# A change to a kernel

A Trainium2 kernel in Tile. Each change is traced through the code before it is run; then its result is given, and at the end why.

## The inputs

From the reference program:

~~~python
D_MODEL = 1024
BATCH = 1
SEQ = 1024
DEPTH = 2
GRID_W = 64
CTX_LEN = 256
N_EVEN = (DEPTH + 1) // 2
N_ODD = DEPTH // 2
EPS = 1e-6
GLA_HEADS = 4
GLA_KEY_W = D_MODEL // 2
GLA_VAL_W = D_MODEL
GLA_KEY_DIM = GLA_KEY_W // GLA_HEADS
GLA_VAL_DIM = GLA_VAL_W // GLA_HEADS
GLA_GATE_RANK = 16
GLA_GATE_NORM = 16.0
HG_DIM = 128
HG_W = D_MODEL
HG_HEADS = HG_W // HG_DIM
LIN_CHUNK = 32
ATT_HEAD_DIM = 64
ATT_Q_HEADS = D_MODEL // ATT_HEAD_DIM
ATT_KV_HEADS = ATT_Q_HEADS // 4
ATT_GROUP = ATT_Q_HEADS // ATT_KV_HEADS
ATT_Q_W = ATT_Q_HEADS * ATT_HEAD_DIM
ATT_KV_W = ATT_KV_HEADS * ATT_HEAD_DIM
WINDOW = 128
ATT_BLOCK = 128
ROPE_BASE = 10000.0
NEG_INF = -1e30
S5_W = D_MODEL
S5_GROUP_CH = 16
S5_GROUPS = S5_W // S5_GROUP_CH
S5_STATE = 64
EV_SPLITS = (GLA_KEY_W, GLA_KEY_W, GLA_VAL_W, 2 * GLA_GATE_RANK, GLA_VAL_W, HG_W, 2 * HG_W, HG_W, HG_W)
EV_IN_W = sum(EV_SPLITS)
EV_OUT_W = GLA_VAL_W + HG_W
OD_SPLITS = (ATT_Q_W, ATT_KV_W, ATT_KV_W, ATT_Q_W, S5_W, S5_W)
~~~

The reference program's inputs, by name, type and shape:

~~~text
x: float32 [1, 1024, 1024]
c: float32 [1, 1024]
ctx: float32 [1, 256, 1024]
c_ctx: float32 [1024]
ada_w: float32 [2, 1024, 3072]
ada_b: float32 [2, 3072]
norm_g: float32 [2, 1024]
final_norm_g: float32 [1024]
ev_w_in: float32 [1, 1024, 8224]
ev_w_out: float32 [1, 2048, 1024]
gla_gk_w: float32 [1, 2, 16, 512]
gla_gk_b: float32 [1, 2, 512]
gla_norm_g: float32 [1, 256]
hgrn_lb_raw: float32 [2, 2, 1024]
hgrn_norm_g: float32 [1, 128]
od_w_in: float32 [1, 1024, 4608]
od_w_out: float32 [1, 2048, 1024]
attn_sink: float32 [1, 16]
s5_lambda_re: float32 [1, 2, 64, 64]
s5_lambda_im: float32 [1, 2, 64, 64]
s5_log_dt: float32 [1, 2, 64]
s5_b_re: float32 [1, 64, 64, 16]
s5_b_im: float32 [1, 64, 64, 16]
s5_c_re: float32 [1, 64, 16, 64]
s5_c_im: float32 [1, 64, 16, 64]
s5_d: float32 [1, 64, 16]
s5_glu_w: float32 [1, 1024, 2048]
~~~

## The kernel

This version passes the check below. Parts that the changes do not touch are left out, as marked.

~~~python
import math
from contextlib import ExitStack
import numpy as np
import concourse.bass as bass
import concourse.tile as tile
from concourse import mybir
F32 = mybir.dt.float32
F32R = mybir.dt.float32r
I32 = mybir.dt.int32
BF16 = mybir.dt.bfloat16
AF = mybir.ActivationFunctionType
OP = mybir.AluOpType
# ... lines 13 to 20 left out
V_NG, V_AB, V_GKB, V_GLAG, V_HGG, V_LB, V_N = 0, 16, 64, 72, 74, 75, 107
C_ID, C_MF, C_MB, C_SC, C_ONE, C_HPI, C_S4, C_N = 0, 128, 256, 384, 384 + 650, 384 + 651, 384 + 652, 384 + 654
def advance(gen):
    try:
        next(gen)
# ... lines 26 to 28 left out
def weave(main, side, nm, ns):
    done = i = 0
    for _ in main:
        i += 1
        while done * nm < ns * i:
            if not advance(side):
                break
            done += 1
    while advance(side):
        pass
class Body:
    def __init__(self, tc, A, stop=None, dump=None):
        self.tc, self.A, self.nc = tc, A, tc.nc
        self.stop, self.dump = stop, dump or {}
        nc = self.nc
        self.V, self.S, self.G, self.T = nc.vector, nc.scalar, nc.gpsimd, nc.tensor
    def split(self, hi, lo, src):
        self.S.activation(hi, src, AF.Copy)
        self.V.tensor_tensor(lo, src, hi.bitcast(F32), op=OP.subtract)
    def mm3(self, ps, sh, sl, mh, ml, first, last):
        T = self.T
        T.matmul(ps, sh, mh, start=first, stop=False)
        T.matmul(ps, sh, ml, start=False, stop=False)
        T.matmul(ps, sl, mh, start=False, stop=last)
    def bank(self, tag, bufs=1, n=512):
        pool = self.pmm if tag == "mm" else self.psum
        return pool.tile([128, n], F32, name=tag, tag=tag, bufs=bufs)
    def h_tiles(self, pool, ci):
        c0, n = CHUNKS[ci]
        return [pool.tile([128, 8, n], F32R, name=f"h{x}{ci}") for x in "hl"] + [c0, n]
    def rstd(self, pool, ss, n, inv):
        V = self.V
        v = pool.tile([128, 3, NB], F32, name="rs", tag="rs", bufs=2)
        a, b, r = (v[:, i, :n] for i in range(3))
        V.tensor_scalar(a, ss, inv, EPS, op0=OP.mult, op1=OP.add)
        V.tensor_scalar(b.bitcast(I32), a.bitcast(I32), 1, None, op0=OP.logical_shift_right)
        V.tensor_scalar(r.bitcast(I32), b.bitcast(I32), -1.0, float(0x5F3759DF), op0=OP.mult, op1=OP.add)
        for _ in range(3):
            V.tensor_tensor(b, r, r, op=OP.mult)
            V.scalar_tensor_tensor(b, b, -0.5, a, op0=OP.mult, op1=OP.mult)
# ... lines 69 to 82 stand in the diff
                self.load(j)
                h = self.pool.tile([128, 1024], F32R, name="whi", tag="whi", bufs=self.hl_b)
# ... lines 85 to 96 stand in the diff
            for a in range(n):
                self.cut(j + a)
            out = [self.hls.pop(j + a) for a in range(n)]
            for a in range(n):
                self.hls[j + a] = None
# ... lines 102 to 111 stand in the diff
            ps = self.bank("mm", 2)
            for ko in range(8):
# ... lines 114 to 121 stand in the diff
        first = True
        for hh, hl, c0, n in hs:
            for o in range(0, n, 128):
                ps = self.bank("mm", 2)
                for ko in range(8):
                    wh, wl = us[ko // 4]
                    w = slice((ko % 4) * 256, (ko % 4) * 256 + 256)
# ... lines 129 to 148 stand in the diff
    def g_ada(self, l, pool, groups):
        V, S, T = self.V, self.S, self.T
        self.ada[l] = self.perm.tile([128, 3, 8, 2], F32, name=f"ada{l}")
        for gi in groups:
            for half in range(2):
                ps = self.bank("o", 2)
                for q in range(4):
                    w = pool.tile([128, 2, 512], F32, name="adaw", tag="adaw", bufs=4)
                    self.nc.sync.dma_start(w, self.A["adaw"][l, gi, half, :, 2 * q:2 * q + 2])
                    wh, wl = (pool.tile([128, 2, 512], F32R, name=f"ada{x}", tag=f"ada{x}", bufs=3) for x in "hl")
                    self.split(wh, wl, w)
                    for k in range(2):
                        ko = 2 * q + k
                        T.matmul(ps[0:4], self.sc4[:, ko], wh[:, k], start=ko == 0, stop=False)
                        T.matmul(ps[0:4], self.sc4[:, ko], wl[:, k], start=False, stop=ko == 7)
                    yield
                row = pool.tile([4, 512], F32, name="adar", tag="adar", bufs=2)
                S.activation(row, ps[0:4], AF.Copy)
                pc = self.bank("y")
                for fb in range(4):
                    T.matmul(pc[:, fb * 2:fb * 2 + 2], row[:, fb * 128:fb * 128 + 128], self.sum4, start=True, stop=True)
                b = self.vecs[:, V_AB + l * 24 + gi * 8 + half * 4:][:, :4]
                V.tensor_tensor(self.ada[l][:, gi, half * 4:half * 4 + 4, :],
                                pc[:, :8].rearrange("p (a b) -> p a b", b=2),
# ... lines 173 to 189 stand in the diff
        V.tensor_scalar(m, self.ada[l][:, 1], 1.0, None, op0=OP.add)
        V.tensor_tensor(m, m, self.vecs[:, V_NG + l * 8:][:, :8][:, :, None].to_broadcast([128, 8, 2]), op=OP.mult)
        self.mod[l] = m
    def gate_bc(self, pool, l, who, name):
        T = self.T
        g = pool.tile([128, 1024], F32, name=name)
        for h in range(2):
            ps = self.bank("mm", 2)
            for fb in range(4):
                T.matmul(ps[:, fb * 128:fb * 128 + 128],
                         self.ada[l][:, 2, h * 4 + fb, who:who + 1].to_broadcast([128, 128]), self.ident,
                         start=True, stop=True)
            self.S.activation(g[:, h * 512:h * 512 + 512], ps, AF.Copy)
        return g
    def norm_group(self, l, pool, xs, ctx, hh, hl, o=0):
        V, S, T = self.V, self.S, self.T
# ... lines 206 to 214 left out
        for f in range(8):
            ps = self.bank("o", 2)
# ... lines 217 to 219 left out
            V.tensor_scalar(t[:, :n * 128], ps[:, :n * 128], self.mod[l][:, f, who:who + 1],
                            self.ada[l][:, 0, f, who:who + 1], op0=OP.mult, op1=OP.add)
            self.split(hh[:, f, o:o + n * 128], hl[:, f, o:o + n * 128], t[:, :n * 128])
    def hgrn_lb(self):
        V, S = self.V, self.S
        raw = self.vecs[:, V_LB:V_LB + 32].rearrange("p (d i h) -> p d i h", d=2, i=2)
        t = self.perm.tile([128, 2, 8], F32, name="lbt")
        V.tensor_tensor(t, raw[:, :, 0], raw[:, :, 1], op=OP.subtract)
        S.activation(t, t, AF.Tanh, scale=0.5)
# ... lines 229 to 231 left out
        V.tensor_scalar(self.lbb, t, 0.25, 0.75, op0=OP.mult, op1=OP.add)
    def heads(self):
        return [("g", h) for h in range(4)] + [("h", h) for h in range(8)]
    def rt(self, name, bufs, shape=(128, 1280), dt=F32):
        return self.rec.tile(list(shape), dt, name=name, tag=name, bufs=bufs)
    def new_kf(self, s):
        if s >= 4 and s % 2 == 0:
            return self.hgp.tile([128, 1280], F32, name="kx", tag="kx", bufs=1)
        return self.rt("kf", 1)
    def g_in(self, s):
        V, S, st = self.V, self.S, self.st
        kind, h = self.heads()[s]
        H = self.hd[s] = {}
        H["q"] = self.rt("q", 2)
        sc = 128 ** -0.5 if kind == "g" else 1.0
        def ev_q(ps, c0, n):
            S.activation(H["q"][:, c0:c0 + n], ps, AF.Copy, scale=sc)
        yield from self.g_fm(st, self.hs, ev_q)
        if kind == "g":
            H["kb"] = self.rt("kb", 2)
            def ev_k(ps, c0, n):
                V.tensor_copy(H["kb"][:, c0:c0 + n], ps)
            yield from self.g_fm(st, self.hs, ev_k)
        else:
            for d, nm in ((0, "kf"), (1, "kb")):
                H[nm] = self.rt("kb", 2) if d else self.new_kf(s)
                def ev_z(ps, c0, n, nm=nm):
                    S.activation(H[nm][:, c0:c0 + n], ps, AF.Tanh, scale=0.5)
                yield from self.g_fm(st, self.hs, ev_z)
    def g_v(self, s):
        kind, h = self.heads()[s]
        if kind == "h" and h % 2:
            self.hd[s]["v"] = [t[:, 128:256] for t in self.vt]
            return
        self.vt = []
        def ev(ps, b):
            t = self.rt("v", 10, (128, 256))
            self.V.tensor_copy(t, ps)
            self.vt.append(t)
        yield from self.g_tm(self.st, self.hs, ev)
        self.hd[s]["v"] = self.vt if kind == "g" else [t[:, :128] for t in self.vt]
    def g_alr(self):
        V, S = self.V, self.S
        self.lr = self.glap.tile([96, 1280], F32R, name="lr")
        def ev(ps, c0, n):
            hi = self.rt("gt", 3, (128, 512), F32R)[:96]
            S.activation(hi[:, :n], ps[:96], AF.Copy)
            V.tensor_copy(self.lr[:, c0:c0 + n], ps[:96])
            V.tensor_tensor(self.lr[32:64, c0:c0 + n], ps[32:64], hi[32:64, :n].bitcast(F32), op=OP.subtract)
        yield from self.g_fm(self.st, self.hs, ev)
    def load_gk(self, h):
# ... lines 283 to 289 stand in the diff
        V, S = self.V, self.S
        kind, h = self.heads()[s]
        H = self.hd[s]
        c0 = half * 640
        if kind == "h":
            t = H["kf" if d == 0 else "kb"][:, c0:c0 + 640]
# ... lines 296 to 298 left out
        b = self.vecs[:, V_GKB + d * 4 + h:][:, :1]
        for o in (0, 320):
            ps = self.bank("y")
            self.T.matmul(ps[:, :320], self.gk[:, d, :], self.lr[:, c0 + o:c0 + o + 320],
                          start=True, stop=True)
            e = self.glap.tile([128, 320], F32, name="lse", tag="lse", bufs=2)
# ... lines 305 to 310 left out
    def g_prep(self, s):
        V, S, G = self.V, self.S, self.G
# ... lines 313 to 316 left out
        H["qf"] = self.rt("qf", 1)
        if kind == "g":
            H["kf"] = self.new_kf(s)
        H["sc"] = {}
        if kind == "g":
            self.load_gk(h)
        for half in range(2):
            cs_ = slice(half * 640, half * 640 + 640)
            for d in range(2):
                nm = "kf" if d == 0 else "kb"
                gp = self.rt("tmp", 4, (128, 10, 65))
                G.memset(gp[:, :, 0:1], 0.0)
                self.prep_gate(s, d, half, gp)
                cs = self.rt("tmp", 4, (128, 10, 65))
# ... lines 331 to 334 left out
                sc = self.rt("sc", 5, (128, 5, 8))
                H["sc"][half, d] = sc
                V.tensor_copy(sc[:, :, 0], m[:, :, 0])
                V.tensor_tensor(sc[:, :, 1], m[:, :, 1], t[:, :, 0], op=OP.add)
                V.tensor_tensor(sc[:, :, 3], t[:, :, 1], m[:, :, 1], op=OP.subtract)
                V.tensor_tensor(sc[:, :, 7], t[:, :, 0], m[:, :, 0], op=OP.subtract)
                V.tensor_tensor(sc[:, :, 2], sc[:, :, 7], t[:, :, 1], op=OP.add)
                V.tensor_tensor(sc[:, :, 6], t[:, :, 0], t[:, :, 1], op=OP.add)
                V.tensor_tensor(sc[:, :, 4 + d], sc[:, :, 7], m[:, :, 1], op=OP.add)
                G.memset(sc[:, :, 5 - d], 0.0)
                S.activation(sc, sc, AF.Exp, scale=es)
                dd = self.rt("tmp", 4, (128, 10, 64))
                V.tensor_tensor(dd, cs[:, :, 1 - d:65 - d], cs[:, :, 32:33].to_broadcast([128, 10, 64]),
                                op=OP.subtract)
                ep = self.rt("tmp", 4, (128, 640))
# ... lines 350 to 358 left out
                    V.tensor_tensor(H[nm][:, cs_], H["kb"][:, cs_], ddf, op=OP.mult)
                yield
    def g_rec(self, s):
        V, S, G, T = self.V, self.S, self.G, self.T
# ... lines 363 to 378 left out
        def stage_a(i):
            bl = (i, BWD[i])
            b = i
            ko = [scaled("ko", k1, d, b, 4, V, 3) for d in range(2)]
# ... lines 383 to 391 left out
            if kt:
                pk = self.bank("kt")
                for d in range(2):
                    T.transpose(pk[:, d * 128:d * 128 + 128], kt[d], self.ident)
                ktT = self.rt("ktT", 2, (128, 256))
                S.activation(ktT, pk[:, :256], AF.Copy)
# ... lines 398 to 402 left out
            at = self.rt("at", 2, (128, 128))
            G.tensor_tensor(at, af, ab, op=OP.add)
            return bl, q2, ktT, at
        def stage_b(i, bl, q2, ktT, at):
            for d in range(2):
                b = bl[d]
                mms = []
                if d == 0:
                    mms.append((at, v[b]))
                if i:
                    mms.append((q2[d], state[d]))
                if mms:
                    ps = self.bank("o", 2)
                    for j, (l, r) in enumerate(mms):
                        T.matmul(ps[:, :dv], l, r, start=j == 0, stop=j == len(mms) - 1)
                    if H["o"][b] is None:
                        H["o"][b] = self.rt("o", 10, (128, 256))[:, :dv]
                        S.activation(H["o"][b], ps[:, :dv], AF.Copy)
# ... lines 421 to 425 left out
                if i < NB - 1:
                    pst = self.bank("st")
                    T.matmul(pst[:, :dv], ktT[:, d * 128:d * 128 + 128], v[b], start=True, stop=True)
                    new = self.rt(f"S{d}", 2, (128, 256))[:, :dv]
                    if i == 0:
                        V.tensor_copy(new, pst[:, :dv])
                    else:
                        V.scalar_tensor_tensor(new, state[d], scal(d, b, 6, 7), pst[:, :dv], op0=OP.mult, op1=OP.add)
                    state[d] = new
            for b in sorted(seen):
                junk = self.rt("junk", 1, (128, 256))
# ... lines 437 to 440 left out
        yield
        for i in range(NB):
# ... lines 443 to 445 left out
            yield
        H["rstd"] = self.rstd(self.rec, H["ss"], NB, 1.0 / dv)
    def gate_tile(self, ps, n):
        t = self.rt("gt", 3, (128, 512))
# ... lines 450 to 452 left out
    def gate_out(self, s, f, t, c0, n):
        V, T = self.V, self.T
# ... lines 455 to 457 left out
        py = self.bank("y")
        for j in range(n // 128):
            b = c0 // 128 + j
            on = self.rt("on", 3, (128, 128))
            V.tensor_scalar(on, H["o"][b][:, f * 128:f * 128 + 128], H["rstd"][:, b:b + 1], None, op0=OP.mult)
            T.transpose(py[:, j * 128:j * 128 + 128], on, self.ident)
        V.scalar_tensor_tensor(t[:, :n], py[:, :n], g, t[:, :n], op0=OP.mult, op1=OP.mult)
        self.nc.sync.dma_start(self.yT0[h * 2 + f if kind == "g" else 8 + h, :, c0:c0 + n], t[:, :n])
    def g_gate(self, s):
        for f in range(2 if s < 4 else 1):
# ... lines 468 to 475 stand in the diff
        def ins(s):
            k, h = hs[s]
            return [(k, h, x) for x in (("q", "k") if k == "g" else ("q", "ff", "fb"))]
# ... lines 479 to 490 stand in the diff
        self.hd = {}
        left, right, gl = ExitStack(), ExitStack(), ExitStack()
# ... lines 493 to 499 stand in the diff
            grp = ((0, 1), (2, 3, 4, 5), (6, 7, 8, 9))
            xs = {}
            def ld(gi):
                for b in grp[gi]:
                    xs[b] = sp.tile([128, 1024], F32, name="xin", tag="xin", bufs=NB)
                    nc.sync.dma_start(xs[b], self.xrow(b))
            ld(0)
            for _ in self.g_ada(0, sp, (1, 0)):
                pass
            self.st.load(0)
            ld(1)
            self.st.load(1)
            ld(2)
            for gi in range(3):
                self.norm_group(0, sp, [xs[b] for b in grp[gi]], gi == 0, *self.hs[gi][:2])
        self.rec = right.enter_context(tc.tile_pool(name="rec", bufs=1, side="right", reuse_waits="tile"))
        self.glap = gl.enter_context(tc.tile_pool(name="gla", bufs=1, side="right", reuse_waits="tile"))
        self.attb = []
        for i in range(2):
            pr = [self.rt(f"att{i}{d}", 1, (128, 128)) for d in range(2)]
# ... lines 520 to 548 stand in the diff
        for _ in self.g_fm(self.st, self.hs, ev):
            pass
        left.close()
        rec = self.g_rec(11)
        def fin():
            yield from rec
            for t, c0, n in last:
                self.gate_out(11, 0, t, c0, n)
                yield
            right.close()
        self.out0(fin())
    def out0(self, side):
        nc, tc, A = self.nc, self.tc, self.A
        self.x1p = self.dram.tile([1280, 1024], F32, name="x1p")
        self.right = ExitStack()
        with tc.tile_pool(name="ow", bufs=1, reuse_waits="tile") as wp:
            gl = self.gate_bc(wp, 0, 0, "gbl")
            gc = self.gate_bc(wp, 0, 1, "gbc")
# ... lines 567 to 570 left out
            weave(self.g_out(A["wo0"], self.yT0, 0, range(NB), gates, self.xrow, part, wp), side, 20, 14)
# ... lines 572 to 575 left out
            self.hs = [self.h_tiles(h1c, 0), self.h_tiles(h1l, 1), self.h_tiles(h1l, 2)]
            xs = {}
            def full(b, x):
# ... lines 579 to 581 left out
                if b % 2:
                    ci = 0 if b < 2 else (1 if b < 6 else 2)
                    self.norm_group(1, wp, [xs.pop(b - 1), xs.pop(b)], b < 2, *self.hs[ci][:2],
                                    o=((b - 1) * 128 - CHUNKS[ci][0]))
            for _ in self.g_out(A["wo0"], self.yT0, 8, range(NB), gates,
                                lambda b: self.x1p[b * 128:b * 128 + 128], full, wp):
                pass
    def xrow(self, b):
        A = self.A
        return A["ctx"][b * 128:b * 128 + 128] if b < 2 else A["x"][(b - 2) * 128:(b - 1) * 128]
    def g_out(self, w, yT, k0, blocks, gates, xsrc, xdst, wp, yo=0, xb=4):
        nc, V, S = self.nc, self.V, self.S
        wt = []
        for k in range(8):
            raw = wp.tile([128, 1024], F32, name="oraw", tag="xr", bufs=xb)
            nc.sync.dma_start(raw, w[k0 + k])
            h = wp.tile([128, 1024], F32R, name="owh", tag="owh", bufs=8)
            lo = wp.tile([128, 1024], F32R, name="owl", tag="owl", bufs=8)
            self.split(h, lo, raw)
            wt.append((h, lo))
        for b in blocks:
            raw = wp.tile([128, 8, 128], F32, name="yraw", tag="yraw", bufs=1)
            nc.sync.dma_start(raw, yT[k0:k0 + 8, :, b * 128 - yo:b * 128 - yo + 128].rearrange("k p t -> p k t"))
            h = wp.tile([128, 8, 128], F32R, name="yh", tag="yh", bufs=2)
            lo = wp.tile([128, 8, 128], F32R, name="yl", tag="yl", bufs=2)
            self.split(h, lo, raw)
            x = wp.tile([128, 1024], F32, name="xr", tag="xr", bufs=xb)
            nc.sync.dma_start(x, xsrc(b))
            for c in (0, 512):
                ps = self.bank("mm", 2)
                for k in range(8):
                    self.mm3(ps, h[:, k], lo[:, k], wt[k][0][:, c:c + 512], wt[k][1][:, c:c + 512], k == 0, k == 7)
                t = wp.tile([128, 512], F32, name="ot", tag="nt", bufs=2)
# ... lines 615 to 618 left out
                yield
# ... lines 620 to 627 left out
    def rope(self, ps, c0, n, scale, dst):
        V, S, T = self.V, self.S, self.T
        r = self.stg.tile([128, 512], F32, name="rp", tag="rp", bufs=3)
        S.activation(r, ps, AF.Copy, scale=scale)
        pp = self.bank("mm", 2)
        T.matmul(pp, self.perm_t, r, start=True, stop=True)
        t = self.stg.tile([128, 512], F32, name="rp", tag="rp", bufs=3)
        lc = slice(c0 - 256, c0 - 256 + n)
        V.tensor_tensor(t, pp, self.rsin[:, lc], op=OP.mult)
        V.tensor_tensor(r, r, self.rcos[:, lc], op=OP.mult)
        V.tensor_tensor(r, r, t, op=OP.add)
        self.nc.sync.dma_start(dst, r)
    def layer1(self):
        nc, tc, A = self.nc, self.tc, self.A
        V, S, G, T = self.V, self.S, self.G, self.T
        dram = self.dram
        oA, oB, oC = self.order1()
# ... lines 645 to 652 left out
        left = ExitStack()
        self.stg = left.enter_context(tc.tile_pool(name="stg", bufs=1, reuse_waits="tile"))
        rot = self.stg.tile([128, 2, 1024], F32, name="rot")
        nc.sync.dma_start(rot, A["rope"])
        self.rcos, self.rsin = rot[:, 0], rot[:, 1]
        self.perm_t = self.stg.tile([128, 128], F32, name="perm_t")
        nc.sync.dma_start(self.perm_t, A["ropeperm"])
        with tc.tile_pool(name="w1", bufs=1, reuse_waits="tile") as wp, \
                tc.tile_pool(name="stu", bufs=1, reuse_waits="tile") as stu:
# ... lines 662 to 668 stand in the diff
                    yield
            def main():
                for i in range(4):
                    def ev_u(ps, b):
                        t = stu.tile([128, 256], F32, name="us", tag="us", bufs=4)
                        S.activation(t, ps, AF.Copy)
                        self.nc.sync.dma_start(uD[b * 128:b * 128 + 128, i * 256:i * 256 + 256], t)
                    yield from self.g_tm(st, self.hs, ev_u)
                def ev_v(ps, b):
                    t = stu.tile([128, 256], F32, name="us", tag="us", bufs=4)
                    S.activation(t, ps, AF.Copy)
                    self.nc.sync.dma_start(vD[b], t)
                yield from self.g_tm(st, self.hs, ev_v)
                for i in range(2):
                    def ev_k(ps, c0, n):
# ... lines 684 to 686 left out
                        r = self.stg.tile([128, 512], F32, name="rp", tag="rp", bufs=3)
                        S.activation(r[:, :n], ps, AF.Copy)
                        self.nc.sync.dma_start(kD[i, :, :n], r[:, :n])
                    yield from self.g_fm(st, self.hs, ev_k)
            weave(main(), tables(), 56, 34)
        self.h1c.close()
# ... lines 693 to 699 stand in the diff
                        lc = slice(c0 - 256, c0 - 256 + n)
                        if kind == "q":
                            self.rope(ps, c0, n, 0.125, qD[i, :, lc])
                        else:
                            t = self.silu2(ps, n)
                            self.nc.sync.dma_start((gaD if kind == "ga" else gsD)[i, :, lc], t)
                    yield from self.g_fm(st, self.hs[1:], ev)
            s5 = S5(self, sp, sp, ps5)
            s5.restore(self.s5par)
            def side():
                for cb in range(8):
                    c = slice(cb * 128, cb * 128 + 128)
                    ul = sp.tile([128, 8, 128], F32, name="ul", tag="ul", bufs=2)
                    nc.sync.dma_start(ul, uD[256:, c].rearrange("(n t) c -> n t c", t=8))
                    ucp = sp.tile([32, 8, 128], F32, name="ucp", tag="ucp", bufs=1)
                    for g in range(8):
                        cg = slice(cb * 128 + g * 16, cb * 128 + g * 16 + 16)
                        nc.sync.dma_start(ucp[:, g].rearrange("n (t h) -> n t h", t=8),
                                          uD[:256, cg].rearrange("(n t) h -> n t h", t=8))
                    yield from s5.g_build(cb)
                    yield from s5.g_run(cb, ul, ucp, self.s5tab)
                    y = ul.rearrange("p t c -> p (t c)")
                    a = sp.tile([128, 1024], F32, name="gel", tag="gel", bufs=1)
# ... lines 723 to 727 left out
                    z = sp.tile([128, 128, 8], F32, name="z", tag="z", bufs=1)
                    for hf in range(2):
                        pz = s5.bank("ut")
                        for t in range(4):
                            T.transpose(pz[:, t * 128:t * 128 + 128], ul[:, hf * 4 + t], self.ident)
                        S.activation(z[:, :, hf * 4:hf * 4 + 4], pz.rearrange("p (t n) -> p n t", t=4), AF.Copy)
                    self.nc.sync.dma_start(zD[cb], z.rearrange("p n t -> p (n t)"))
                    yield
            weave(main(), side(), 2 * len(oB), 8 * 9)
# ... lines 737 to 743 left out
        with ExitStack() as low:
            right = ExitStack()
            ap = right.enter_context(tc.tile_pool(name="att", bufs=1, side="right", reuse_waits="tile"))
            pa = right.enter_context(tc.tile_pool(name="psum2", bufs=1, space=PSUM, reuse_waits="tile"))
            def main():
                with tc.tile_pool(name="zt", bufs=1, reuse_waits="tile") as zp, \
                        tc.tile_pool(name="w1c", bufs=1, reuse_waits="tile") as wp:
                    yield from self.g_glu(zp, wp, zD, gsD, [len(oA) + len(oB) + i for i in range(len(oC))])
                wp = self.wp = low.enter_context(tc.tile_pool(name="ow1", bufs=1, reuse_waits="tile"))
                self.gl = self.gate_bc(wp, 1, 0, "gbl")
                def part(b, x):
                    nc.sync.dma_start(x2p[b * 128:b * 128 + 128], x)
                yield from self.g_out(A["wo1"], self.yT1, 8, lat, lambda b: self.gl,
                                      lambda b: self.x1[b * 128:b * 128 + 128], part, wp, yo=256, xb=3)
            weave(main(), self.g_att(ap, pa, qD, kD, vD, gaD), 48, 36)
            right.close()
            wp = self.wp
# ... lines 761 to 768 left out
                r = self.rstd(fp, ss[:, :1], 1, 1.0 / D)
                V.scalar_tensor_tensor(x, x, r, fg, op0=OP.mult, op1=OP.mult)
                nc.sync.dma_start(A["out"][(b - 2) * 128:(b - 1) * 128], x)
            for _ in self.g_out(A["wo1"], self.yT1, 0, lat, lambda b: self.gl, lambda b: x2p[b * 128:b * 128 + 128],
                                full, wp, yo=256, xb=3):
                pass
# ... lines 775 to 781 stand in the diff
                nc.sync.dma_start(t, zD[cb, :, c0:c0 + n])
                self.split(zh[:, cb], zl[:, cb], t)
        for i in range(8):
            tb = {}
            def ev_b(ps, c0, n):
                t = tb[c0] = wp.tile([128, 512], F32, name="tb", tag="tb", bufs=3)
                S.activation(t, ps, AF.Tanh, scale=0.25)
            def ev_a(ps, c0, n):
                t = tb[c0]
                g = wp.tile([128, 512], F32, name="gsl", tag="gsl", bufs=2)
# ... lines 792 to 795 left out
            yield from self.g_fm(st, hz, ev_b)
            yield from self.g_fm(st, hz, ev_a)
    def show(self, *srcs):
        with self.tc.tile_pool(name="dbg", bufs=2) as dbg:
# ... lines 800 to 805 left out
    def g_att(self, ap, pa, qD, kD, vD, gaD):
        nc, V, S, G, T = self.nc, self.V, self.S, self.G, self.T
# ... lines 808 to 814 left out
        def tl(name, shape, bufs, dt=F32):
            return ap.tile(list(shape), dt, name=name, tag=name, bufs=bufs)
        def ptb():
            return pa.tile([128, 512], F32, name="pt", tag="pt", bufs=1)
        for g in range(4):
            src = kD[g // 2, (g % 2) * 64:(g % 2) * 64 + 64]
            kh, kl = tl("kh", (128, 1280), 1, F32R), tl("kl", (128, 1280), 1, F32R)
            for c in (slice(0, 256), slice(256, 1280)):
                kr = tl("qr", (128, 1024), 2)[:, :c.stop - c.start]
                nc.sync.dma_start(kr[0:64], src[:, c])
                nc.sync.dma_start(kr[64:128], src[:, c])
# ... lines 826 to 829 left out
            S.activation(vh[:, :, 0:64], vr, AF.Copy)
# ... lines 831 to 834 left out
            for h in range(4):
                qr = tl("qr", (128, 1024), 2)
                src = qD[2 * g + h // 2, (h % 2) * 64:(h % 2) * 64 + 64]
                nc.sync.dma_start(qr[0:64], src)
                nc.sync.dma_start(qr[64:128], src)
                q = tl("qa", (128, 1024), 5, F32R)
                S.activation(q, qr, AF.Copy)
                V.tensor_tensor(q[64:128], qr[64:128], q[64:128].bitcast(F32), op=OP.subtract)
                qa.append(q)
            yield
            for n in range(8):
# ... lines 846 to 848 left out
                st = tl("ast", (128, 4, 4), 2)
                rm, nm, sm, es = (st[:, i] for i in range(4))
                ps_, qs = [], slice(n * 128, n * 128 + 128)
                for h in range(4):
                    sc = pa.tile([128, 1024], F32, name="sc", tag="sc", bufs=2)
                    for o, kc, kn in ((256, 0, 256), (512, 256 + lo * 128, nk * 128)):
                        T.matmul(sc[:, o:o + kn], qa[h][:, qs], kh[:, kc:kc + kn], start=True, stop=False)
                        T.matmul(sc[:, o:o + kn], qa[h][:, qs], kl[:, kc:kc + kn], start=False, stop=True)
# ... lines 857 to 899 left out
    def run(self):
        nc, tc, A = self.nc, self.tc, self.A
        with ExitStack() as ctx:
            self.perm = ctx.enter_context(tc.tile_pool(name="perm", bufs=1))
# ... lines 904 to 907 left out
            self.vecs = self.perm.tile([128, V_N], F32, name="vecs")
# ... lines 909 to 923 left out
            with tc.tile_pool(name="psum0", bufs=1, space=PSUM, reuse_waits="tile") as self.psum:
                self.layer0()
            if self.stop == "x1":
                with tc.tile_pool(name="dbg", bufs=2) as dbg:
# ... lines 928 to 938 left out
class S5:
    def __init__(self, K, par, work, ps):
        self.K, self.A, self.nc = K, K.A, K.nc
        self.V, self.S, self.G, self.T = K.V, K.S, K.G, K.T
        self.par, self.work, self.ps = par, work, ps
    def wt(self, name, shape, bufs, dt=F32):
        return self.work.tile(list(shape), dt, name=name, tag=name, bufs=bufs)
    def bank(self, tag, bufs=1):
        return self.ps.tile([128, 512], F32, name=tag, tag=tag, bufs=bufs)
    def exp(self, out, x, k, f):
        V = self.V
# ... lines 950 to 964 left out
    def params(self):
        V, S, par = self.V, self.S, self.par
        tt, ts, stt = V.tensor_tensor, V.tensor_scalar, V.scalar_tensor_tensor
        raw = self.wt("s5raw", (128, 3, 64), 1)
# ... lines 969 to 973 left out
        dt, wr, wi, em, n, r, sn, cm, cs, e1, a, b, w1 = (w[:, i] for i in range(13))
# ... lines 975 to 988 left out
        S.activation(cm, r, AF.Sin, scale=0.5)
# ... lines 990 to 1039 left out
        wh = self.wt("s5h", (128, 64), 1, F32R)
        V.tensor_copy(wh, w1)
        wh = wh.bitcast(F32)
        tt(dt, w1, wh, op=OP.subtract)
# ... lines 1044 to 1047 left out
        ts(phl, wh, i3, None, op0=OP.mult)
# ... lines 1049 to 1062 left out
        S.activation(s8, a, AF.Sin, scale=TURN)
        S.activation(b, a, AF.Sin, scale=TURN / 2)
# ... lines 1065 to 1070 left out
        self.pc = p[:, 1472:].rearrange("p (i g t) -> p i g t", i=2, t=8)
# ... lines 1072 to 1082 left out
    def g_build(self, cb):
        V, S, G, T, K = self.V, self.S, self.G, self.T, self.K
# ... lines 1085 to 1090 left out
        br, bi, cr, ci = (bc[:, i] for i in range(4))
# ... lines 1092 to 1111 left out
        self.ct = [self.wt("ct", (128, 4, 2, 128), 2) for _ in range(2)]
        pk = self.bank("sk")
        for j in range(0, 8, 4):
# ... lines 1115 to 1120 left out
            gr, gi = tmp("G", 2), tmp("G", 2)
# ... lines 1122 to 1162 left out
        V, S = self.V, self.S
# ... lines 1164 to 1181 left out
    def g_run(self, cb, ul, ucp, tabs):
        V, S, G, T, K = self.V, self.S, self.G, self.T, self.K
# ... lines 1184 to 1186 left out
        for j in range(0, 8, 2):
            bt, ct = self.bt[j // 4], self.ct[j // 4]
# ... lines 1189 to 1210 left out
            for w in (a, d):
                y = self.wt("ysc", (128, 2, 192), 3)
                for g in range(2):
                    dec = self.k5[:, 2, cb * 8 + j + g:cb * 8 + j + g + 1]
                    V.tensor_tensor_scan(y[0:64, g, 1:161], dec[0:64].to_broadcast([64, 160]), w[0:64, g, :], 0.0,
                                         op0=OP.mult, op1=OP.add)
                    V.tensor_tensor_scan(y[64:128, g, 190:158:-1], dec[64:128].to_broadcast([64, 32]),
                                         w[64:128, g, 31::-1], 0.0, op0=OP.mult, op1=OP.add)
                    V.tensor_tensor_scan(y[64:128, g, 158:30:-1], dec[64:128].to_broadcast([64, 128]),
                                         w[64:128, g, 159:31:-1], y[64:128, g, 159:160], op0=OP.mult, op1=OP.add)
                xs.append(y[:, :, 32:160])
# ... lines 1222 to 1230 left out
            po = self.bank("yo")
            for g in range(2):
                o = po[:, g * 128:g * 128 + 128]
                T.matmul(o, ut[:, g, 32:160], mt[:, j + g].rearrange("p t h -> p (t h)"), start=True, stop=False)
                T.matmul(o, a[:, g], ct[:, j % 4 + g, 0], start=False, stop=False)
                T.matmul(o, c[:, g], ct[:, j % 4 + g, 1], start=False, stop=True)
            S.activation(ul[:, :, j * 16:j * 16 + 32].rearrange("p t (g h) -> p g t h", g=2),
                         po[:, :256].rearrange("p (g t h) -> p g t h", g=2, t=8), AF.Copy)
            yield
def consts():
    c = np.zeros((128, C_N), np.float32)
    i = np.arange(128)
    c[:, C_ID:C_ID + 128] = np.eye(128)
    c[:, C_MF:C_MF + 128] = i[:, None] <= i[None]
    c[:, C_MB:C_MB + 128] = i[:, None] >= i[None]
    m = np.ones((10, 65))
    m[:, 0] = 0
    c[:, C_SC:C_SC + 650] = m.reshape(-1)
    c[:, C_ONE] = 1.0
    c[:, C_HPI] = math.pi / 2
    c[0:4, C_S4:C_S4 + 2] = np.tile(np.eye(2), (2, 1))
    return c
def fm_unit(w):
    return w.reshape(8, 128, 128).transpose(1, 0, 2).reshape(128, 1024)
def tm_units(w):
    a = w.reshape(2, 4, 128, 256).transpose(0, 2, 1, 3).reshape(2, 128, 1024)
    return [a[0], a[1]]
def s5_host(f, A):
    def st(a):
        return a.transpose(0, 2, 1).reshape(128, 64)
    ldt = np.broadcast_to(f["s5_log_dt"][0][:, :, None], (2, 64, 64))
    A["s5p"] = np.stack([st(f["s5_lambda_re"][0]), st(f["s5_lambda_im"][0]), st(ldt)], 1)
    b = [f[n][0].transpose(1, 0, 2) for n in ("s5_b_re", "s5_b_im")]
    c = [f[n][0].transpose(2, 0, 1) for n in ("s5_c_re", "s5_c_im")]
    m = np.stack(b + c, 1).reshape(64, 4, 8, 128).transpose(0, 2, 1, 3).reshape(64, 8, 512)
    A["s5bc"] = np.concatenate([m, m], 0)
    d = np.zeros((128, 64, 16), np.float32)
# ... lines 1268 to 1270 left out
    j = np.arange(160)
    A["nidx"] = np.concatenate([np.broadcast_to(j, (64, 160)),
                                np.broadcast_to(np.where(j < 32, 31 - j, 191 - j), (64, 160))]).astype(np.float32)
    sh = np.zeros((128, 352), np.float32)
    sh[np.arange(128), np.arange(128) + 112] = 1
    A["shift"] = sh
def host(inp):
    f = {k: np.asarray(v) for k, v in inp.items()}
    A = {"x": f["x"][0], "ctx": f["ctx"][0], "cst": consts()}
    A["cc"] = np.stack([f["c"][0].reshape(128, 8), f["c_ctx"].reshape(128, 8)], 1)
    A["adaw"] = f["ada_w"].reshape(2, 128, 8, 3, 2, 512).transpose(0, 3, 4, 1, 2, 5)
    def cols(a):
        return a.reshape(-1, 128).T
    A["vecs"] = np.concatenate([cols(f["norm_g"]), cols(f["ada_b"]), cols(f["gla_gk_b"]), cols(f["gla_norm_g"]),
                                cols(f["hgrn_norm_g"]), cols(f["hgrn_lb_raw"])], 1)
    W = f["ev_w_in"][0]
    o = np.cumsum([0, 512, 512, 1024, 32, 1024, 1024, 2048, 1024, 1024])
    aq, ak, av, alr, ag, bq, bf, bi, bg = (W[:, o[i]:o[i + 1]] for i in range(9))
# ... lines 1289 to 1294 stand in the diff
        kind, h, x = u
        c = slice(h * 128, h * 128 + 128)
        if x == "q":
            us.append(fm_unit((aq if kind == "g" else bq)[:, c]))
        elif x == "k":
            us.append(fm_unit(ak[:, c]))
        elif x in ("ff", "fb"):
            us.append(fm_unit(bf[:, (x == "fb") * 1024:][:, c]))
        elif x[0] == "v":
            w = av[:, h * 256:h * 256 + 256] if kind == "g" else bi[:, h * 128:h * 128 + 256]
            us.append(tm_units(w)[int(x[1])])
        else:
            us.append(fm_unit(ag[:, h * 256 + int(x[1]) * 128:][:, :128] if kind == "g" else bg[:, c]))
    A["w0"] = np.stack(us)
    gk = np.zeros((96, 2, 512), np.float32)
    for r in range(3):
        for d in range(2):
            gk[r * 32 + d * 16:r * 32 + d * 16 + 16, d] = f["gla_gk_w"][0, d]
    A["gk"] = gk
    s5_host(f, A)
    W = f["od_w_in"][0]
    o = np.cumsum([0, 1024, 256, 256, 1024, 1024, 1024])
    q, k, v, ga, u, gs = (W[:, o[i]:o[i + 1]] for i in range(6))
    glu = f["s5_glu_w"][0]
    src = {"u": u, "v": v, "k": k, "q": q, "ga": ga, "gs": gs, "a": glu[:, :1024], "b": glu[:, 1024:]}
    A["w1"] = np.stack([tm_units(src[n][:, i // 2 * 256:i // 2 * 256 + 256])[i % 2] if n in "uv"
                        else fm_unit(src[n][:, i * 128:i * 128 + 128]) for ph in B.order1() for n, i in ph])
    A["wo1"] = f["od_w_out"][0].reshape(16, 128, 1024)
    A["fg"] = f["final_norm_g"]
    A["sink"] = f["attn_sink"][0]
    i = np.arange(128)
    A["amask"] = np.stack([np.where(i[None] >= i[:, None], 0, -1e30), np.where(i[None] <= i[:, None], 0, -1e30)],
                          1).astype(np.float32)
    A["ii"] = np.concatenate([np.eye(64), np.eye(64)]).astype(np.float32)
    freqs = np.float32(10000.0) ** (-np.arange(16, dtype=np.float32) / np.float32(16))
    t = np.arange(1024)
    pos = np.stack([t // 64, t % 64]).astype(np.float32)
    ang = (pos[(i // 32) % 2] * freqs[i % 16][:, None]).astype(np.float32).astype(np.float64)
    A["rope"] = np.stack([np.cos(ang), np.sin(ang)], 1).astype(np.float32)
    pm = np.zeros((128, 128), np.float32)
    for m in range(128):
        if m % 32 < 16:
            pm[m + 16, m] = -1
# ... lines 1338 to 1345 stand in the diff
    import concourse.bacc as bacc
    from concourse.bass_utils import run_bass_kernel_spmd
    arrays = {f"in_{n}": a for n, a in host(inputs).items()}
    nc = bacc.Bacc("TRN2", target_bir_lowering=False, num_devices=1)
    aps = {n[3:]: nc.dram_tensor(n, a.shape, mybir.dt.from_np(a.dtype), kind="ExternalInput").ap()
           for n, a in arrays.items()}
# ... lines 1352 to 1355 left out
    return r.results[0]["out"].reshape(1, 1024, 1024)
~~~

## The check

Each version is built for the chip and then run in the instruction-level simulator with its race detector on. The run must end, and the outputs must be finite and agree with the reference within bounds. A version can fail by a data race, a semaphore race, a deadlock, NaN or inf, wrong values, a read of memory that it has not written, or a refusal by the build. The simulator fills memory that was never written with NaN and refuses most reads of bytes that still belong to an earlier tile. Tile gives a tile its slot at its first write; tiles of one tag take their slots in the order in which the code first writes them, while other ready work may be reordered; a deadlock over slots is found when the kernel is built.

## Change 1, to the kernel above

~~~diff
--- before.py
+++ after.py
@@ -69,14 +69,14 @@
             V.scalar_tensor_tensor(r, b, 1.5, r, op0=OP.add, op1=OP.mult)
         return r
     class Stream:
-        def __init__(self, K, src, pool, order, raw=1, hl=3):
-            self.K, self.src, self.pool, self.order = K, src, pool, order
+        def __init__(self, K, pool, order, raw=1, hl=3):
+            self.K, self.pool, self.order = K, pool, order
             self.raw_b, self.hl_b = raw, hl
             self.raws, self.hls, self.i = {}, {}, 0
         def load(self, j):
             if j < len(self.order) and j not in self.raws and j not in self.hls and len(self.raws) < self.raw_b:
                 t = self.pool.tile([128, 1024], F32, name="wraw", tag="wraw", bufs=self.raw_b)
-                self.K.nc.sync.dma_start(t, self.src[self.order[j]])
+                self.K.nc.sync.dma_start(t, self.order[j])
                 self.raws[j] = t
         def cut(self, j):
             if j < len(self.order) and j not in self.hls:
@@ -85,12 +85,6 @@
                 l = self.pool.tile([128, 1024], F32R, name="wlo", tag="wlo", bufs=self.hl_b)
                 self.K.split(h, l, self.raws.pop(j))
                 self.hls[j] = (h, l)
-        def raw(self):
-            j = self.i
-            self.i += 1
-            self.load(j)
-            self.hls[j] = None
-            return self.raws.pop(j)
         def get(self, n=1):
             j = self.i
             self.i += n
@@ -102,10 +96,10 @@
             self.load(j + n)
             self.load(j + n + 1)
             return out
-        def ahead(self):
-            self.cut(self.i)
-            self.load(self.i + 1)
-            self.load(self.i + 2)
+        def ahead(self, k):
+            self.cut(self.i + k)
+            self.load(self.i + k + 1)
+            self.load(self.i + k + 2)
     def g_fm(self, st, hs, evac):
         (wh, wl), = st.get()
         for ci, (hh, hl, c0, n) in enumerate(hs):
@@ -114,8 +108,8 @@
                 w = slice(ko * 128, ko * 128 + 128)
                 self.mm3(ps[:, :n], wh[:, w], wl[:, w], hh[:, ko, :], hl[:, ko, :], ko == 0, ko == 7)
             evac(ps[:, :n], c0, n)
-            if ci == 0:
-                st.ahead()
+            if ci < st.hl_b - 1:
+                st.ahead(ci)
             yield
     def g_tm(self, st, hs, evac):
         us = st.get(2)
@@ -129,20 +123,19 @@
                     self.mm3(ps[:, :256], hh[:, ko, o:o + 128], hl[:, ko, o:o + 128], wh[:, w], wl[:, w],
                              ko == 0, ko == 7)
                 evac(ps[:, :256], (c0 + o) // 128)
-                if first:
-                    st.ahead()
+                if first and st.hl_b > 2:
+                    st.ahead(0)
                 first = False
                 yield
     def silu_c(self, pool, sp):
         V, S = self.V, self.S
-        c = pool.tile([128, 2, 8], F32, name="cc")
-        t = pool.tile([128, 2, 8], F32, name="ct")
+        c = sp.tile([128, 2, 8], F32, name="cc")
+        t = sp.tile([128, 2, 8], F32, name="ct")
         self.nc.sync.dma_start(c, self.A["cc"])
         S.activation(t, c, AF.Tanh, scale=0.5)
         V.scalar_tensor_tensor(t, t, 1.0, c, op0=OP.add, op1=OP.mult)
         V.tensor_scalar(t, t, 0.5, None, op0=OP.mult)
-        self.sc = t
-        r = self.sc4 = sp.tile([128, 8, 4], F32R, name="sc4")
+        r = self.sc4 = pool.tile([128, 8, 4], F32R, name="sc4")
         tv = t.rearrange("p w k -> p k w")
         V.tensor_copy(r[:, :, 0:2], tv)
         V.tensor_tensor(r[:, :, 2:4], tv, r[:, :, 0:2].bitcast(F32), op=OP.subtract)
@@ -173,17 +166,31 @@
                                 b[:, :, None].to_broadcast([128, 4, 2]), op=OP.add)
         if 1 in groups:
             self.modulation(l)
-    def g_ada1(self, st, l, gi, fb):
-        V, T = self.V, self.T
+    def ada_unit(self, j):
+        V, S, T = self.V, self.S, self.T
+        l, gi, cb = self.ada_cols()[j // 2]
         if l not in self.ada:
             self.ada[l] = self.perm.tile([128, 3, 8, 2], F32, name=f"ada{l}")
-        w = st.raw().rearrange("p (k f) -> p k f", k=8)
+        (wh, wl), = self.st.get()
         ps = self.bank("y")
-        for ko in range(8):
-            T.matmul(ps[:, 0:2], w[:, ko], self.sc[:, :, ko], start=ko == 0, stop=ko == 7)
-        c = V_AB + l * 24 + gi * 8 + fb
-        V.tensor_scalar(self.ada[l][:, gi, fb, :], ps[:, 0:2], self.vecs[:, c:c + 1], None, op0=OP.add)
-        st.load(st.i)
+        for k in range(4):
+            c = slice(k * 256, k * 256 + 256)
+            sc = self.sc4[:, j % 2 * 4 + k]
+            T.matmul(ps[0:4, 0:256], sc, wh[:, c], start=k == 0, stop=False)
+            T.matmul(ps[0:4, 0:256], sc, wl[:, c], start=False, stop=k == 3)
+        if j % 2 == 0:
+            self.adar = self.rt("adar", 1, (4, 256))
+            S.activation(self.adar, ps[0:4, 0:256], AF.Copy)
+        else:
+            r = self.adar
+            V.tensor_tensor(r, r, ps[0:4, 0:256], op=OP.add)
+            pc = self.bank("y")
+            for f in range(2):
+                T.matmul(pc[:, f * 2:f * 2 + 2], r[:, f * 128:f * 128 + 128], self.sum4, start=True, stop=True)
+            b = self.vecs[:, V_AB + l * 24 + gi * 8 + cb * 2:][:, :2]
+            V.tensor_tensor(self.ada[l][:, gi, cb * 2:cb * 2 + 2, :], pc[:, :4].rearrange("p (a b) -> p a b", b=2),
+                            b[:, :, None].to_broadcast([128, 2, 2]), op=OP.add)
+        self.st.ahead(0)
     def modulation(self, l):
         V = self.V
         m = self.perm.tile([128, 8, 2], F32, name=f"mod{l}")
@@ -283,7 +290,7 @@
         V, S = self.V, self.S
         raw = self.glap.tile([96, 2, 128], F32, name="gkraw", tag="gkraw", bufs=1)
         self.nc.sync.dma_start(raw, self.A["gk"][:, :, h * 128:h * 128 + 128])
-        self.gk = self.glap.tile([96, 2, 128], F32R, name="gk", tag="gk", bufs=2)
+        self.gk = self.glap.tile([96, 2, 128], F32R, name="gk", tag="gk", bufs=1)
         S.activation(self.gk, raw, AF.Copy)
         V.tensor_tensor(self.gk[64:96], raw[64:96], self.gk[64:96].bitcast(F32), op=OP.subtract)
     def prep_gate(self, s, d, half, gp):
@@ -468,8 +475,14 @@
             def ev(ps, c0, n):
                 self.gate_out(s, f, self.gate_tile(ps, n), c0, n)
             yield from self.g_fm(self.st, self.hs, ev)
-    def ada_units(self):
-        return [(0, 2, f) for f in range(8)] + [(1, g, f) for g in range(3) for f in range(8)]
+    def ada_cols(self):
+        return [(0, 2, f) for f in range(4)] + [(1, g, f) for g in range(3) for f in range(4)]
+    def ada_at(self, s, x):
+        if s in (1, 2):
+            return x in ("q", "o0")
+        if s < 3:
+            return False
+        return x in ("q", "ff", "o0") or (x == "fb" and s % 2 == 0)
     def order0(self):
         u = ["lr", ("g", 0, "q"), ("g", 0, "k"), ("g", 0, "v0"), ("g", 0, "v1")]
         hs = self.heads()
@@ -479,12 +492,20 @@
         def vs(s):
             k, h = hs[s]
             return [] if k == "h" and h % 2 else [(k, h, "v0"), (k, h, "v1")]
+        na = 0
         for s in range(12):
-            if s + 1 < 12:
-                u += ins(s + 1) + vs(s + 1)
             k, h = hs[s]
-            u += [(k, h, "o0"), (k, h, "o1")] if k == "g" else [(k, h, "o0")]
+            new = ins(s + 1) + vs(s + 1) if s + 1 < 12 else []
+            for x in new + ([(k, h, "o0"), (k, h, "o1")] if k == "g" else [(k, h, "o0")]):
+                u.append(x)
+                if s < 11 and self.ada_at(s, x[2]):
+                    u.append(("ada", na))
+                    na += 1
+        assert na == 2 * len(self.ada_cols())
         return u
+    def units0(self):
+        it = iter(range(1000))
+        return [self.A["wada"][x[1]] if x[0] == "ada" else self.A["w0"][next(it)] for x in self.order0()]
     def layer0(self):
         nc, tc, A = self.nc, self.tc, self.A
         hs = self.heads()
@@ -493,7 +514,7 @@
         hp = left.enter_context(tc.tile_pool(name="h0", bufs=1, reuse_waits="tile"))
         wp = left.enter_context(tc.tile_pool(name="w0", bufs=1, reuse_waits="tile"))
         self.hs = [self.h_tiles(hp, i) for i in range(3)]
-        self.st = self.Stream(self, A["w0"], wp, list(range(len(self.order0()))))
+        self.st = self.Stream(self, wp, self.units0())
         with tc.tile_pool(name="st0", bufs=1, side="right", reuse_waits="tile") as sp:
             self.silu_c(self.perm, sp)
             self.hgrn_lb()
@@ -520,29 +541,29 @@
             for t in pr:
                 self.G.memset(t, 0.0)
             self.attb.append(pr)
-        for g in (self.g_alr(), self.g_in(0), self.g_v(0), self.g_prep(0)):
+        for g in (self.g_alr(), self.g_in(0)):
             for _ in g:
                 pass
+        weave(self.g_v(0), self.g_prep(0), 10, 4)
+        nada = [0]
         for s in range(11):
             if s == 3:
                 gl.close()
                 self.hgp = gl.enter_context(tc.tile_pool(name="hg", bufs=1, side="right", reuse_waits="tile"))
-                sta = self.Stream(self, A["wada"], self.hgp, list(range(32)))
-                units = iter(self.ada_units())
-            def with_ada(gen, every):
+            def with_ada(gen, names):
                 for i, _ in enumerate(gen):
                     yield
-                    if s >= 3 and i % every == every - 1:
-                        self.g_ada1(sta, *next(units))
+                    if i % 3 == 2 and i // 3 < len(names) and self.ada_at(s, names[i // 3]):
+                        self.ada_unit(nada[0])
+                        nada[0] += 1
             def main_b():
                 yield from self.g_v(s + 1)
-                yield from with_ada(self.g_gate(s), 6 if s == 3 else 3)
-            weave(with_ada(self.g_in(s + 1), 3), self.g_rec(s), 6 if hs[s + 1][0] == "g" else 9, 11)
+                yield from with_ada(self.g_gate(s), ("o0", "o1"))
+            weave(with_ada(self.g_in(s + 1), ("q", "k") if hs[s + 1][0] == "g" else ("q", "ff", "fb")), self.g_rec(s), 6 if hs[s + 1][0] == "g" else 9, 11)
             nb = (6 if hs[s][0] == "g" else 3) + (0 if hs[s + 1][0] == "h" and hs[s + 1][1] % 2 else 10)
             weave(main_b(), self.g_prep(s + 1), nb, 4)
             self.hd.pop(s)
         gl.close()
-        assert next(units, None) is None
         last = []
         def ev(ps, c0, n):
             last.append((self.gate_tile(ps, n), c0, n))
@@ -662,7 +683,7 @@
             s5 = S5(self, stu, stu, None)
             s5.params()
             self.nc.sync.dma_start(self.s5par, s5.pall)
-            st = self.Stream(self, A["w1"], wp, list(range(len(oA))))
+            st = self.Stream(self, wp, [A["w1"][i] for i in range(len(oA))])
             def tables():
                 for j in range(32):
                     s5.table(2 * j, self.s5tab[j])
@@ -693,7 +714,7 @@
         with tc.tile_pool(name="w1b", bufs=1, reuse_waits="tile") as wp, \
                 tc.tile_pool(name="s5", bufs=1, side="right", reuse_waits="tile") as sp, \
                 tc.tile_pool(name="psum1", bufs=1, space=PSUM, reuse_waits="tile") as ps5:
-            st = self.Stream(self, A["w1"], wp, [len(oA) + i for i in range(len(oB))], hl=2)
+            st = self.Stream(self, wp, [A["w1"][len(oA) + i] for i in range(len(oB))], hl=2)
             def main():
                 for kind, i in oB:
                     def ev(ps, c0, n):
@@ -775,7 +796,7 @@
     def g_glu(self, zp, wp, zD, gsD, order):
         nc, V, S = self.nc, self.V, self.S
         hz = [[zp.tile([128, 8, 512], F32R, name=f"z{x}{c}") for x in "hl"] + [c * 512, 512] for c in range(2)]
-        st = self.Stream(self, self.A["w1"], wp, order, hl=2)
+        st = self.Stream(self, wp, [self.A["w1"][i] for i in order], hl=2)
         for cb in range(8):
             for zh, zl, c0, n in hz:
                 t = wp.tile([128, 512], F32, name="zr", tag="zr", bufs=2)
@@ -1289,6 +1310,8 @@
     B = Body.__new__(Body)
     us = []
     for u in B.order0():
+        if u[0] == "ada":
+            continue
         if u == "lr":
             us.append(fm_unit(np.concatenate([alr] * 4, 1)))
             continue
@@ -1338,8 +1361,8 @@
         else:
             pm[m - 16, m] = 1
     A["ropeperm"] = pm
-    A["wada"] = np.stack([f["ada_w"][l][:, gi * 1024 + fb * 128:][:, :128].reshape(128, 1024)
-                          for l, gi, fb in B.ada_units()])
+    A["wada"] = np.stack([f["ada_w"][l][:, gi * 1024 + cb * 256:][:, :256].reshape(128, 8, 256)[:, k:k + 4].reshape(128, 1024)
+                          for l, gi, cb in B.ada_cols() for k in (0, 4)])
     A["wo0"] = f["ev_w_out"][0].reshape(16, 128, 1024)
     return {k: np.ascontiguousarray(v) for k, v in A.items()}
 def kernel(**inputs):
~~~

### Trace

1. The diff in order.
 - `Stream` drops `src`; `order` becomes a list of DRAM slices. `raw()` goes; `ahead(k)` cuts `i+k` (tags `wraw` 1 slot, `whi`/`wlo` `hl_b` slots).
 - `g_fm` calls `ahead(ci)` for `ci < hl_b-1`; `g_tm` calls `ahead(0)` only if `hl_b > 2`.
 - `silu_c`: `cc`, `ct` move to the temporary pool, `sc4` to `perm`; `self.sc` goes.
 - `ada_unit` replaces `g_ada1`: bank tag `y`, new tag `adar` [4,256] in `rec`.
 - `gk` bufs go from 2 to 1.
 - `ada_cols`, `ada_at`, `order0`, `units0` merge the ada units into the layer-0 stream.
 - `layer0`: `g_v(0)` is woven with `g_prep(0)`, the second stream goes, and `with_ada` takes names.
 - Three layer-1 `Stream` calls are reshaped; the host skips ada entries in `w0` and relays `wada`.

2. Can `cut` pop an index that is not in `raws`? With one raw slot, `load(j)` does nothing while another index is held, and `raws.pop(j)` would then fail. First trip, `g_alr`: raws {0}; `get` cuts 0 and loads 1. At ci 0, `ahead(0)` cuts 1 and loads 2. At ci 1, `ahead(1)` cuts 2 and loads 3. State: hls {1,2}, raws {3}. Next `get` takes 1; `load(2)` is skipped because it is in hls, `load(3)` because it is in raws. At ci 0, `cut(2)` does nothing; at ci 1, `cut(3)` pops 3 and 4 is loaded. The raw slot always holds the lowest uncut index, since every chain of loads rises from the last cut.

3. The same for a pair: hls {j,j+1}, raws {j+2}. `get(2)` takes both; `ahead(0)` cuts j+2 and loads j+3. The following `g_fm` takes j+2; at ci 0 `cut(j+3)` pops the right one, at ci 1 j+4. A pair after an ada unit has hls {j}, raws {j+1}, so the second cut finds its data. Past the end, `j < len(self.order)` stops both calls.

4. Is the fourth `whi` ever needed while three are live? In `g_fm` at ci 1 the live ones are current, i and i+1, which is three. In `g_tm` they are the pair plus one. In `ada_unit` the preceding unit's matmuls are all written already, and `ahead(0)` leaves at most the current one and its successors already cut. So no allocation in program order waits on a reader that comes later in the code. With `hl=2`, `g_fm` does only `ahead(0)`, as before: current plus one.

5. Does the consuming order match the listed order? `g_in` yields three times per unit, so after i = 2, 5, 8 the unit's matmuls are complete and the next `get` has not run. `with_ada` then calls `ada_unit` for `names[i // 3]`, the place where `order0` appended `("ada", na)`. For s=3: q, ada, ff, ada, fb, v0, v1, o0, ada, o1. At run time `g_in(4)` gives q, ada, ff, ada, fb; `g_v(4)` takes the pair; `g_gate(3)` gives o0, ada at i=2, then o1. They agree. For s=10: q, ada, ff, ada, fb, ada, no v because h is 7, then o0, ada. After the last yield the loop in `weave` resumes `main`, so the trailing ada call does run.

6. Count: s=1 and s=2 give 2 each; s=3,5,7,9 give 3 each; s=4,6,8,10 give 4 each. 4 + 12 + 16 = 32, and `2 * len(ada_cols())` = 2 × 16 = 32. The assert holds. `"lr"[0]` is `"l"`, so neither `units0` nor the host mistakes it. The side generators in the weaves do not draw from the stream in their printed lines.

7. Values of `ada_unit`. The host takes 256 columns at `gi*1024 + cb*256`, reshapes to (128, 8, 256), and takes k 0–3, then 4–7. Row p*8+k meets `sc4[:, k]`, which comes from `cc` reshaped (128, 8). Even j uses `sc4` 0–3, odd j 4–7. The bias starts at `cb*2`, two columns; `pc[:, :4]` splits as (2 blocks, 2 who), written to `cb*2:cb*2+2`. Both halves of w meet hi and lo of c, and `sum4` adds rows as in `g_ada`. All 32 units are done by s=10, before `out0` reads `ada[0]` group 2. The caller of `modulation(1)` is in left-out lines.

8. PSUM. `ps[0:4, 0:256]` is one group, `start` only on its first matmul, all inside one bank. For odd j, `pc` takes the one `y` slot after `V.tensor_tensor(r, r, ps...)`, the last reader of `ps`; the `pc` matmuls also need `r`. The two starts in `pc` write separate columns and neither accumulates afterwards; the Trainium skill's PSUM page says `first_mm` clears bits and not data, so the first pair of columns survives. The add has one PSUM input, within the VectorE limit.

9. Is `adar` kept between halves? It has one slot; the even unit writes it whole, the odd unit updates it and feeds the `sum4` matmuls, and the next even unit comes after. `rec` is open through all of this. Nothing else in the printed lines uses that tag.

10. Does anything read the moved small tiles late? `sc4` now lives in `perm`, so reads after `st0` closes are sound. `c` and `t` are read only within `silu_c`. `self.sc` has no printed reader left. `sum4` was not made in the printed `silu_c` or `layer0`, so it comes from left-out lines; `g_ada` already relies on it.

11. `gk` with one slot: `load_gk` runs at the start of a `g_prep`, after all four `prep_gate` calls of the previous head. Its activation waits for those matmuls' release, and no later line reads the old tile. This costs overlap only.

12. `weave(g_v(0), g_prep(0), 10, 4)`: the first prep step runs after one block of v, before `H["v"]` is set. The loop already does the same with `g_v(s+1)` inside `main_b`. `g_prep` needs `lr`, q and `kb`, which `g_alr` and `g_in(0)` completed. Banks `mm` and `y` are separate tags.

13. Space. While `gla` is open: `adar` +1024 bytes, `gk` −1024, net 0. While `hg` is open: `wraw` −4096, `adar` +1024. In `out0`, `rec` is 1024 larger beside `ow`. Printed `ow` tags: 8192 + 16384 + 65536 + 4096 + 16384 + 4096 = 114688 bytes. The `gla` phase puts h0 81920, w0 28672 and gla 5120+1024+1024+2560 = 9728 beside the same `rec`, 120320 in all, 5632 more than printed `ow`. Left-out `ow` tags could use some of that; the total cannot be formed, and no printed line shows an overflow.

14. Forecast: no fault is found on the printed lines. The riskiest access is `ahead(1)` taking the third `whi`/`wlo` slot while the stream is shared with ada units; `ci < st.hl_b - 1`, together with the rising load order, closes it. What remains is unseen space in `out0`. The version should pass.

Verdict before the run: it passes the check (chance of passing: 88 in 100).

### Result

The version passed the check.

## Why change 1 passed

A near version was refused by the build:

~~~text
ValueError: Not enough space for pool "gla" with 10.5 kb per partition, max_allocated=0 in MemoryType.SB. There was 9.59375 kb per partition left
  Pool allocated at kernel.py:537
  line 1377, in kernel: Body(tc, aps).run()
  line 923, in run: with ExitStack() as ctx:
~~~

From that version to this one:

~~~diff
--- before.py
+++ after.py
@@ -291,5 +291,5 @@
         raw = self.glap.tile([96, 2, 128], F32, name="gkraw", tag="gkraw", bufs=1)
         self.nc.sync.dma_start(raw, self.A["gk"][:, :, h * 128:h * 128 + 128])
-        self.gk = self.glap.tile([96, 2, 128], F32R, name="gk", tag="gk", bufs=2)
+        self.gk = self.glap.tile([96, 2, 128], F32R, name="gk", tag="gk", bufs=1)
         S.activation(self.gk, raw, AF.Copy)
         V.tensor_tensor(self.gk[64:96], raw[64:96], self.gk[64:96].bitcast(F32), op=OP.subtract)
~~~

The deciding place is SBUF while the pool `gla` is open. The new `self.adar = self.rt("adar", 1, (4, 256))` adds 256 × 4 = 1024 bytes per partition to `rec`, which is open at the same time. The line that pays for it is `self.gk = self.glap.tile([96, 2, 128], F32R, name="gk", tag="gk", bufs=1)`: one slot of 2 × 128 × 4 = 1024 bytes instead of two.

The near version differs only in `bufs=2` there, and its message gives the numbers: 10.5 kb wanted, 9.59375 kb left. The printed tags of `gla` add up to the same request. `lr` takes 5120 bytes, `gkraw` 1024, two `gk` slots 2048 and two `lse` slots 2560, 10752 bytes in all, which is 10.5 KiB. With one slot it is 9728 bytes against 9824 free, so 96 bytes remain.

One slot is also sound in time. `load_gk` is called once per head of kind `"g"`, in `g_prep` before its loop over halves, and the previous head's `prep_gate` matmuls, the readers of the old tile, stand earlier in the code. The deciding rule, that a pool must fit what is left, comes from the message; the sizes come from the code. Nothing here was run on a chip.

The trace in hindsight. The forecast was right. Steps 11 and 13 decided it: one `gk` slot is sound, and with `gla` open `adar` +1024 and `gk` −1024 give net 0. Recounted, 9728 bytes for `gla` agrees with the message, which leaves 96 bytes spare. Step 14 did not rank this place and named the third `whi`/`wlo` slot and `out0` instead.

Step 9 is false in "Nothing else in the printed lines uses that tag": `g_ada` has `row = pool.tile([4, 512], F32, name="adar", tag="adar", bufs=2)`, though in the pool `st0`, closed before `rec` opens.

The result settles the space doubt of step 13 for `out0`: the build accepted it. Steps 7, 10 and 13 leaned in part on left-out lines.

To carry over. When a change adds a tile to a pool that stays open beside another, add up in bytes every pool open at that time. Then check that a slot removed elsewhere pays for it, and that the old tile's readers all come before its next write in the code.
